# A change to a kernel

A Trainium2 kernel in Tile. Each change is traced through the code before it is run; then its result is given, and at the end why.

## The inputs

From the reference program:

~~~python
D_MODEL = 1024
BATCH = 1
SEQ = 256
DEPTH = 2
D_FF = 2816
NORM_EPS = 1e-5
CONV_W = 3
HEAD_SIZE = 64
N_HEADS = D_MODEL // HEAD_SIZE
D_DECAY_LORA = 64
D_AAA_LORA = 64
D_MV_LORA = 32
D_GATE_LORA = 160
GN_EPS = 64e-5
N_MIX = 6
N_CONV = (DEPTH + 1) // 2
N_RWKV = DEPTH // 2
N_VRES = max(N_RWKV - 1, 0)
kernel_name = "hybrid_shortconv_rwkv7_macaron"
_drawn_inputs = setup_inputs
def setup_inputs(seed: int = 0) -> dict:
    key = jax.random.key(seed)
    ks = iter(jax.random.split(key, 40))
    nrm = lambda shape, scale: jax.random.normal(next(ks), shape, jnp.float32) * scale
    uni = lambda shape, lo, hi: jax.random.uniform(next(ks), shape, jnp.float32, lo, hi)
    D, F, H, N = D_MODEL, D_FF, N_HEADS, HEAD_SIZE
    R = N_RWKV
    return {
        "x": nrm((BATCH, SEQ, D), 1.0),
        "norm_g": 1.0 + nrm((DEPTH, 3, D), 0.02),
        "final_g": 1.0 + nrm((D,), 0.02),
        "ffn_w_gu": nrm((DEPTH, 2, D, 2 * F), D ** -0.5),
        "ffn_w_d": nrm((DEPTH, 2, F, D), F ** -0.5),
        "conv_w_in": nrm((N_CONV, D, 3 * D), D ** -0.5),
        "conv_w": nrm((N_CONV, CONV_W, D), CONV_W ** -0.5),
        "conv_w_out": nrm((N_CONV, D, D), D ** -0.5),
        "rwkv_mu": uni((R, N_MIX, D), 0.0, 1.0),
        "rwkv_w_rkv": nrm((R, 3, D, D), D ** -0.5),
        "rwkv_w0": uni((R, D), -5.0, 1.0),
        "rwkv_w1": nrm((R, D, D_DECAY_LORA), D ** -0.5),
        "rwkv_w2": nrm((R, D_DECAY_LORA, D), 0.1 * D_DECAY_LORA ** -0.5),
        "rwkv_a0": nrm((R, D), 0.1),
        "rwkv_a1": nrm((R, D, D_AAA_LORA), D ** -0.5),
        "rwkv_a2": nrm((R, D_AAA_LORA, D), 0.1 * D_AAA_LORA ** -0.5),
        "rwkv_g1": nrm((R, D, D_GATE_LORA), D ** -0.5),
        "rwkv_g2": nrm((R, D_GATE_LORA, D), D_GATE_LORA ** -0.5),
        "rwkv_k_k": 0.85 + nrm((R, D), 0.02),
        "rwkv_k_a": 1.0 + nrm((R, D), 0.02),
        "rwkv_r_k": nrm((R, H, N), 0.1),
        "rwkv_ln_w": 1.0 + nrm((R, D), 0.02),
        "rwkv_ln_b": nrm((R, D), 0.02),
        "rwkv_w_o": nrm((R, D, D), D ** -0.5),
        "rwkv_v0": 1.0 + nrm((N_VRES, D), 0.1),
        "rwkv_v1": nrm((N_VRES, D, D_MV_LORA), D ** -0.5),
        "rwkv_v2": nrm((N_VRES, D_MV_LORA, D), 0.1 * D_MV_LORA ** -0.5),
    }
def setup_inputs(seed=0):
    import zlib
    import numpy as np
    out = dict(_drawn_inputs(seed))
    spreads = {}
    factors = {'final_g': 21.532,
     'rwkv_w1': 8.0,
     'rwkv_w2': 8.0,
     'rwkv_a0': 2.925,
     'rwkv_a1': 4.096,
     'rwkv_a2': 3.281,
     'rwkv_k_k': 200.0,
     'rwkv_k_a': 6.442,
     'rwkv_ln_w': 58.918,
     'rwkv_ln_b': 61.254}
    for name, (base, spread) in spreads.items():
        noise = np.random.default_rng([zlib.crc32(name.encode()), seed]).standard_normal(out[name].shape)
        drawn = base * np.exp(spread * noise) if base else spread * noise
        out[name] = __import__('jax').numpy.asarray(drawn.astype(out[name].dtype))
    for name, factor in factors.items():
        out[name] = (out[name] * factor).astype(out[name].dtype)
    return out
~~~

## The kernel

This version passes the check below. Parts that the changes do not touch are left out, as marked.

~~~python
from collections import deque
from contextlib import ExitStack, contextmanager, nullcontext
from types import SimpleNamespace
import concourse.bass as bass
import concourse.tile as tile
from concourse import mybir
from concourse._compat import with_exitstack
from concourse.masks import make_identity
F32 = mybir.dt.float32
F32R = mybir.dt.float32r
AF = mybir.ActivationFunctionType
ALU = mybir.AluOpType
AX = mybir.AxisListType
T = 256
D = 1024
F = 2816
H = 16
KT = D // 128
FT = F // 128
KAPPA = 0.6065306597126334
class Trunk:
    def __init__(self, ctx, tc, bufs):
        self.tc, self.nc = tc, tc.nc
        nc = tc.nc
        self.const = ctx.enter_context(tc.tile_pool(name="const", bufs=1))
        self.rwp = ctx.enter_context(tc.tile_pool(name="rwp", bufs=1))
        self.front = ctx.enter_context(tc.tile_pool(name="front", bufs=1))
# ... lines 28 to 34 stand in the diff
        self.x = self.const.tile([128, 2, D], F32, name="x")
        self.nhalf = self.fixed_cols(8)
        nc.gpsimd.memset(self.nhalf, -0.5)
    def load(self, dst, src):
        return self.tc.keep_in_program_order(self.nc.sync.dma_start(dst, src))
    def mm(self, out, lhsT, rhs):
        self.tc.keep_in_program_order(self.nc.tensor.matmul(out, lhsT, rhs, start=True, stop=True))
    def tp(self, out, in_):
        self.tc.keep_in_program_order(self.nc.tensor.transpose(out=out, in_=in_, identity=self.ident))
    def fixed_cols(self, n):
        c0 = self.fixed_used
        self.fixed_used += n
        return self.fixed[:, c0:c0 + n]
    @contextmanager
    def wide_weights(self):
        with self.tc.tile_pool(name="wp", bufs=1, reuse_waits="tile") as self.wp:
            yield
    @contextmanager
    def banks(self, **bufs):
        with self.tc.tile_pool(name="ps", bufs=1, space=bass.MemoryType.PSUM, reuse_waits="tile") as ps:
            self.ps, self.bank_bufs = ps, bufs
            self.mm_tags = deque(bufs)
            yield
    def bank(self, tag, name=None):
        return self.ps.tile([128, 512], F32, tag=tag, name=name or tag, bufs=self.bank_bufs[tag])
    def mm_bank(self, name):
        self.mm_tags.rotate(-1)
        return self.bank(self.mm_tags[-1], name)
    def tr_bank(self, name):
        return self.trp.tile([128, 512], F32, tag="tr", name=name, bufs=2)
    def weights(self, src, shape, name, between=()):
        nc = self.nc
        raw = self.wp.tile(shape, F32, tag="raw", name="raw_" + name, bufs=self.raw_bufs)
        hi = self.wp.tile(shape, F32R, tag="whi", name="hi_" + name, bufs=self.hi_bufs)
        lo = self.wp.tile(shape, F32R, tag="wlo", name="lo_" + name, bufs=self.lo_bufs)
        n = shape[1] // (len(between) + 1)
        for i in range(len(between) + 1):
            ks = slice(i * n, i * n + n)
            if isinstance(src, tuple):
                self.load(raw[:, ks, 0], src[0][:, ks])
                self.load(raw[:, ks, 1], src[1][:, ks])
            else:
                self.load(raw[:, ks], src[:, ks])
            if i < len(between):
                between[i]()
            nc.scalar.copy(hi[:, ks], raw[:, ks])
            nc.vector.tensor_tensor(lo[:, ks], raw[:, ks], hi[:, ks].bitcast(F32), ALU.subtract)
        return hi, lo
    def product(self, out, xh, xl, wh, wl, start, stop, keep=lambda z: z):
        mm = self.nc.tensor.matmul
        keep(mm(out, xh, wh, start=start, stop=False))
        keep(mm(out, xh, wl, start=False, stop=False))
        keep(mm(out, xl, wh, start=False, stop=stop))
    def split(self, hi, lo, src, keep=lambda z: z):
        keep(self.nc.scalar.copy(hi, src))
        keep(self.nc.vector.tensor_tensor(lo, src, hi.bitcast(F32), ALU.subtract))
    def wide(self, shape, name, tag="xg", bufs=3):
        return self.front.tile(shape, F32, name=name, tag=tag, bufs=bufs)
    def bcast_row(self, row, name):
        g = self.wide([128, D], name, "g", 2)
        for h in range(2):
            hs = slice(h * 512, h * 512 + 512)
            self.load(g[:, hs], row[hs].partition_broadcast(128))
        return g
    def halves(self, t):
        nc, pool = self.nc, self.front
        junk = self.wide([128, D], "junk")
# ... lines 102 to 113 left out
    def norm_T(self, g_row, first=None):
# ... lines 115 to 119 left out
        def step(t, h):
# ... lines 121 to 125 left out
            def post():
                pt = self.tr_bank(f"xT{t}{h}")
# ... lines 128 to 171 left out
    def project_out(self, ah, al, kt, w, alpha, groups, step, out, kc=2):
# ... lines 173 to 176 left out
        for n in groups:
            ws = [self.weights(w[(k0 + kc * i) * 128:(k0 + kc * i + kc) * 128, :].rearrange("(k p) n -> p k n", p=128),
                               [128, kc, D], "o") for i in range(n)]
            last = k0 + kc * n == kt
# ... lines 181 to 204 left out
    def ffn_weights(self, w_gu, c=0, kh=0, between=()):
        wv = w_gu.rearrange("(k p) f -> p k f", p=128)
        return self.weights(tuple(wv[:, 4 * kh:4 * kh + 4, u * F + c * 256:u * F + c * 256 + 256] for u in range(2)),
                            [128, 4, 2, 256], "gu", between)
    def conv_weights(self, w_in, c=0, kh=0):
        wv = w_in.rearrange("(k p) f -> p k f", p=128)[:, 4 * kh:4 * kh + 4]
# ... lines 211 to 223 left out
        for kh in range(2):
# ... lines 225 to 233 left out
    def ffn(self, normed, w_gu, w_d, follow):
        nc, tc = self.nc, self.tc
        with tc.tile_pool(name="ffn", bufs=1, side="right", reuse_waits="tile") as pool, \
# ... lines 237 to 242 left out
            for c in range(FT // 2):
                ps = (normed.ps if normed.ps and c == 0 else
                      self.inner(normed, "gu", lambda c, kh: self.ffn_weights(w_gu, c, kh), c))
                pt = self.tr_bank("aT").rearrange("p (j t) -> p j t", j=2)
# ... lines 247 to 260 left out
    def conv(self, normed, w_in, cw, w_out, follow):
        nc, tc = self.nc, self.tc
        with tc.tile_pool(name="conv", bufs=1, reuse_waits="tile") as pool, self.banks(mm=6):
# ... lines 264 to 268 left out
            for c in range(4):
                ps = project(c)
                pt = self.tr_bank("zT").rearrange("p (j t) -> p j t", j=2)
                for t in range(2):
# ... lines 273 to 276 left out
                    for j in range(2):
                        nc.tensor.transpose(out=pt[:, j, t * 128:t * 128 + 128], in_=z[:, j * 128:(j + 1) * 128],
                                            identity=self.ident)
                for j in range(2):
                    k = 2 * c + j
                    nc.vector.tensor_scalar(cT[:, k], pt[:, j], cw[:, 2, k:k + 1], None, op0=ALU.mult)
                    nc.vector.scalar_tensor_tensor(cT[:, k, 1:], pt[:, j, :T - 1], cw[:, 1, k:k + 1], cT[:, k, 1:],
                                                   ALU.mult, ALU.add)
                    nc.vector.scalar_tensor_tensor(cT[:, k, 2:], pt[:, j, :T - 2], cw[:, 0, k:k + 1], cT[:, k, 2:],
                                                   ALU.mult, ALU.add)
            for c in range(2):
                ps = project(4 + c)
                b = pool.tile([128, 2, 512], F32, name="b", tag="b", bufs=2)
                for t in range(2):
                    nc.scalar.activation(b[:, t], ps[t], AF.Copy, scale=rstd[t])
                for i in range(2):
                    pt = self.tr_bank("bT").rearrange("p (j t) -> p j t", j=2)
                    for t in range(2):
                        for j in range(2):
                            jj = 2 * i + j
                            nc.tensor.transpose(out=pt[:, j, t * 128:t * 128 + 128],
                                                in_=b[:, t, jj * 128:jj * 128 + 128], identity=self.ident)
                    ks = slice(4 * c + 2 * i, 4 * c + 2 * i + 2)
                    u = pool.tile([128, 2, T], F32, name="u", tag="u", bufs=2)
                    nc.vector.tensor_tensor(u, pt, cT[:, ks], ALU.mult)
# ... lines 302 to 305 left out
    def channel_vectors(self, rows, src_list):
        nc = self.nc
        v = self.const.tile([rows, 128], F32, name="cvec")
        r0 = 0
        for src in src_list:
            s = src.rearrange("m (k p) -> (m k) p", p=128)
            self.load(v[r0:r0 + s.shape[0]], s)
            r0 += s.shape[0]
        pt = self.tr_bank("cvT")
        nc.tensor.transpose(out=pt[:, :rows], in_=v, identity=self.ident[:rows, :rows])
        vT = self.fixed_cols(rows)
        nc.vector.tensor_copy(vT, pt[:, :rows])
        return vT
    def wkv_constants(self):
        nc = self.nc
        sel = nc.gpsimd.affine_select
        def tri(op):
            m = self.fixed_cols(64)
            nc.gpsimd.memset(m, 1.0)
            for e in range(2):
                r = slice(64 * e, 64 * e + 64)
                sel(out=m[r], in_=m[r], pattern=[[1, 64]], base=0, channel_multiplier=-1, compare_op=op, fill=0.0)
            return m
        self.masks = self.fixed[:, self.fixed_used:self.fixed_used + 128]
        self.strict = tri(ALU.is_gt)
        self.incl = tri(ALU.is_ge)
        self.lev = {}
        for l in (1, 2, 4, 8, 16):
            self.lev[l] = m = self.fixed_cols(64)
            nc.gpsimd.memset(m, 0.0)
            for e in range(2):
                r = slice(64 * e, 64 * e + 64)
                v = m[r].rearrange("p (b h r) -> p b h r", h=2, r=l)[:, :, 0]
                nc.gpsimd.memset(v, 1.0)
                nb = 32 // l
                sel(out=v, in_=v, pattern=[[-2 * l, nb], [0, l]], base=-l, channel_multiplier=1,
                    compare_op=ALU.is_ge, fill=0.0)
                sel(out=v, in_=v, pattern=[[2 * l, nb], [0, l]], base=2 * l - 1, channel_multiplier=-1,
                    compare_op=ALU.is_ge, fill=0.0)
                sel(out=m[r], in_=m[r], pattern=[[-1, 64]], base=0, channel_multiplier=1,
# ... lines 346 to 351 stand in the diff
            r = slice(64 * e, 64 * e + 64)
            nc.gpsimd.tensor_copy(self.cum[r, r], self.incl[r])
    def wkv_static(self, pool):
        nc = self.nc
        self.xfix, self.p32 = [], []
        for i in range(2):
            xfix = pool.tile([128, 4, 64], F32, name=f"xfix{i}")
            p32 = pool.tile([128, 4, 64], F32, name=f"p32{i}")
            for z in (xfix, p32):
                for e in range(2):
                    r = slice(64 * e, 64 * e + 64)
                    nc.gpsimd.tensor_copy(z[r], self.ident[r, r].unsqueeze(1).broadcast_to([64, 4, 64]))
            self.xfix.append(xfix)
            self.p32.append(p32)
# ... lines 366 to 438 stand in the diff
    def wkv_chunk(self, pool, u, c, first, nxt, y):
        nc = self.nc
        ar, bkt, br, tt, hvu, pc = u["ar"], u["bkt"], u["br"], u["tt"], u["hvu"][c], u["pc"][:, :, c]
        if first:
            for e in range(2):
                nc.gpsimd.memset(hvu[64 * e:64 * e + 64, :, e], 0.0)
        ps = self.bank("ch").rearrange("p (i q m) -> p i q m", i=4, q=2)
        both = [(p, e, slice(64 * e, 64 * e + 64), slice(64 - 64 * e, 128 - 64 * e)) for p in range(2) for e in range(2)]
        halves = both[0:2]
        for p, e, re, ro in both:
# ... lines 449 to 454 stand in the diff
            hp = pool.tile([128, 2, 64], F32, name="hp", bufs=1)
            for _, e, re, ro in halves:
                nc.gpsimd.tensor_tensor(hp[re], hvu[re, :, e], pc[re].unsqueeze(2).broadcast_to([64, 2, 64]), ALU.mult)
# ... lines 458 to 463 stand in the diff
            nc.scalar.copy(self.tokens(y, c, e), ps[ro, 2])
        yield
        if nxt is not None:
            for p, e, re, ro in both:
# ... lines 468 to 473 stand in the diff
                    nc.vector.tensor_scalar(nxt[re, p, e], ps[re, 3, p], pc[re, p:p + 1], None, op0=ALU.mult)
                else:
                    nc.vector.scalar_tensor_tensor(nxt[re, p, e], ps[re, 3, p], pc[re, p:p + 1], hp[re, p], ALU.mult,
                                                   ALU.add)
        for _, e, re, ro in halves:
# ... lines 479 to 495 stand in the diff
        out = []
        for k0 in range(0, KT, 4):
            w = self.rwp.tile([128, 4, 128], F32, tag="raw", name="wa1", bufs=4)
            for i, src in enumerate((w1, a1)):
                self.load(w[:, :, 64 * i:64 * i + 64],
                          src[k0 * 128:k0 * 128 + 512].rearrange("(k p) n -> p k n", p=128))
            prev = self.rwp.tile([128, 4, 128], F32, tag="whi", name="wprev", bufs=5)
            here = self.rwp.tile([128, 4, 128], F32, tag="wlo", name="where", bufs=5)
            for i in range(2):
                for k in range(4):
                    cs = slice(64 * i, 64 * i + 64)
                    nc.gpsimd.tensor_scalar(prev[:, k, cs], w[:, k, cs], mu[:, 3 + i, k0 + k:k0 + k + 1], None,
                                            op0=ALU.mult)
            nc.gpsimd.tensor_tensor(here, w, prev, ALU.subtract)
            out.append((here, prev))
        return out
    def rwkv(self, normed, mu, wa1, prm, follow, w_gu, ctx):
        nc, tc = self.nc, self.tc
        with tc.tile_pool(name="rwkv", bufs=1, side="right", reuse_waits="tile") as cp:
            xs = {n: [cp.tile([128, KT, T], F32R, name=f"x{n}{p}") for p in "hl"] for n in "rv"}
            xs["k"] = [self.front.tile([128, KT, T], F32R, name="x" + p) for p in "hl"]
# ... lines 517 to 530 stand in the diff
            lora = []
            for n in "wa":
                lT = cp.tile([65, T], F32, name=n + "T")
                nc.vector.memset(lT[64:65], 1.0)
                o = cp.tile([65, D], F32, name=n + "2")
                lora.append((lT, o))
            krv = {}
            def project(q, n, bank, keep=lambda z: z):
                w = prm["w_rkv"]["rkv".index(n)]
                xh, xl = xs[n]
                at = {}
                def run(k0, ws):
                    if k0 == 0:
                        at["ps"] = self.bank(bank).rearrange("p (t n) -> p t n", t=2)
                    (wh, wl), = ws
                    for t in range(2):
                        ts = slice(t * 128, t * 128 + 128)
                        for k in range(k0, k0 + 2):
                            self.product(at["ps"][:, t], xh[:, k, ts], xl[:, k, ts], wh[:, k - k0], wl[:, k - k0],
                                         k == 0 and t == 0, k == KT - 1 and t == 1, keep)
                    if k0 == KT - 2:
                        krv[q, n] = cp.tile([128, 2, 256], F32, name="p" + n, bufs=3 if n == "v" else 2)
                        nc.scalar.copy(krv[q, n], at["ps"])
                return [([w[k0 * 128:k0 * 128 + 256, q * 256:q * 256 + 256]], lambda ws, k0=k0: run(k0, ws))
                        for k0 in range(0, KT, 2)]
            with tc.tile_pool(name="rwkvA", bufs=1, reuse_waits="tile") as pool, self.banks(mm=6):
                P = [p for q in (1, 2, 3) for n in "krv" for p in project(q, n, "pj", self.tc.keep_in_program_order)]
                loaded = {}
                def ahead():
                    for i in range(4):
                        loaded[i] = [self.narrow(P[i][0][0], "n")]
                self.rwkv_inputs(pool, normed.xn, mu, wa1, prm, xs, lora, gT, project, row_loads, ahead)
                with tc.issue_after(self.last_rs.ins):
                    self.wkv_static(cp)
            first = []
            def first_weights():
                wv = w_gu.rearrange("(k p) f -> p k f", p=128)
                for kh in range(2):
                    hi, lo = (cp.tile([128, 4, 2, 256], F32R, name=f"w{kh}{p}", tag=f"x{'rv'[kh]}{p}") for p in "hl")
# ... lines 570 to 578 stand in the diff
                                      first_weights(), first)
        return out
    def rwkv_inputs(self, pool, xn, mu, wa1, prm, xs, lora, gT, project, row_loads, ahead):
        nc = self.nc
        hT = pool.tile([128, KT, T + 1], F32, name="hT")
        nc.vector.memset(hT[:, :, 0:1], 0.0)
        wa = self.mm_bank("wa")
        for t in range(2):
            for h in range(2):
                pt = self.tr_bank("hT")
                for j in range(4):
                    nc.tensor.transpose(out=pt[:, j * 128:(j + 1) * 128],
                                        in_=xn[t][:, h * 512 + j * 128:h * 512 + (j + 1) * 128], identity=self.ident)
                nc.scalar.copy(hT[:, 4 * h:4 * h + 4, 1 + t * 128:129 + t * 128],
                               pt.rearrange("p (k t) -> p k t", k=4))
            for k in range(KT):
                for i, w in enumerate(wa1[k // 4]):
# ... lines 596 to 599 left out
        nc.scalar.copy(lora[1][0][0:64], wa[64:128, 0:T])
        h0 = hT[:, :, 1:T + 1]
        xx = pool.tile([128, KT, T], F32, name="xx")
        for t in range(2):
            ts = slice(t * 128, t * 128 + 128)
            nc.vector.tensor_tensor(xx[:, :, ts], hT[:, :, ts], h0[:, :, ts], ALU.subtract)
        def mix(i, k0, n):
            m = pool.tile([128, n, T], F32, name="xs", bufs=3)
            for k in range(k0, k0 + n):
                nc.vector.scalar_tensor_tensor(m[:, k - k0], xx[:, k], mu[:, i, k:k + 1], h0[:, k],
                                               ALU.mult, ALU.add)
# ... lines 611 to 615 left out
        def lora_in(i, w, outs):
            n = w.shape[1]
            ws = pool.tile([128, KT, n], F32, name=f"l{i}")
            self.load(ws, w.rearrange("(k p) n -> p k n", p=128))
            ps = [self.mm_bank("l") for _ in outs]
# ... lines 621 to 630 left out
            for z, o in zip(ps, outs):
                self.tc.keep_in_program_order(nc.scalar.activation(o, z[:o.shape[0], 0:T], AF.Tanh, scale=0.5))
                nc.vector.tensor_scalar(o, o, 0.5, 0.5, op0=ALU.mult, op1=ALU.add)
        mix_split(1, "k")
        for src, run in project(0, "k", "mm"):
            run([self.narrow(z, "k", True) for z in src])
        for i, n in enumerate("wa"):
            self.load(lora[i][1][0:64], prm[n + "2"])
            self.load(lora[i][1][64:65], prm[n + "0"])
        row_loads()
        mix_split(0, "r")
        for src, run in project(0, "r", "mm"):
            run([self.narrow(z, "r", True) for z in src])
        mix_split(2, "v")
        for src, run in project(0, "v", "mm"):
            run([self.narrow(z, "v", True) for z in src])
        lora_in(5, prm["g1"], [gT[:, 0], gT[0:32, 1]])
        for j in range(1, 4):
            nc.gpsimd.tensor_copy(gT[32 * j:32 * j + 32, 1], gT[0:32, 1])
    def rwkv_heads(self, pool, prm, krv, lora, gT, g2, rows, row_tile, P, loaded, follow,
                   first_weights, first):
        nc = self.nc
        tt = nc.vector.tensor_tensor
        hd = lambda z: z.rearrange("p (h j) -> p h j", j=64)
        bc = lambda z: z.unsqueeze(2).broadcast_to([128, 4, 64])
        T2 = lambda name, b=1: pool.tile([128, 256], F32, name=name, bufs=b)
        s4 = lambda name, b=2: pool.tile([128, 4], F32, name=name, bufs=b)
        us, o = [], {}
        keep = self.tc.keep_in_program_order
# ... lines 660 to 667 stand in the diff
            P, iP, PP, kk, b, am, rt = (T2(i) for i in ("P", "iP", "PP", "kk", "b", "am", "rt"))
            sa = pool.tile([128, 2, 256], F32, name="sa")
# ... lines 670 to 694 stand in the diff
            nc.vector.scalar_tensor_tensor(am, a, 1.0, rows[q, "k_a"], ALU.subtract, ALU.mult)
            nc.vector.scalar_tensor_tensor(am, am, 1.0, k, ALU.add, ALU.mult)
# ... lines 697 to 720 stand in the diff
            u["y"] = T2("y", 2)
            for c in range(2):
                nxt = u["hvu"][1] if c == 0 else us[n + 1]["hvu"][0] if n % 2 == 0 else None
                yield from self.wkv_chunk(pool, u, c, n % 2 == 0 and c == 0, nxt, u["y"])
        def finish(n):
            q, t = divmod(n, 2)
            ts, cs = slice(t * 128, t * 128 + 128), slice(q * 256, q * 256 + 256)
            u, v, y = us[n], krv[q, "v"][:, t], us[n]["y"]
            s1, s2, rn = s4("s1"), s4("s2"), s4("rn4b")
            bv = T2("bv")
# ... lines 731 to 742 stand in the diff
            qs = slice(32 * q, 32 * q + 32)
            keep(nc.tensor.matmul(gp, gT[:, 0, ts], g2[0][:, cs], start=True, stop=False))
            keep(nc.tensor.matmul(gp, gT[qs, 1, ts], g2[1][qs], start=False, stop=True))
            tt(hd(y), hd(y), bc(rn), ALU.mult)
# ... lines 747 to 752 stand in the diff
            pt = self.bank("fin", "oT").rearrange("p (k t) -> p k t", k=4)[:, 0:2]
            for j in range(2):
                self.tp(pt[:, j], y[:, j * 128:(j + 1) * 128])
            self.split(o[q][0][:, :, ts], o[q][1][:, :, ts], pt)
            yield
        def out_steps(q, order, banks=("pj",), step=None):
            ws = {}
            def run(t, h, new):
                if new:
                    ws[h] = new
                ts, hs = slice(t * 128, t * 128 + 128), slice(h * 512, h * 512 + 512)
                ps = self.bank(banks[h % len(banks)])
                oh, ol = o[q]
                for n, (wh, wl) in enumerate(ws[h]):
                    for j in range(2):
                        self.product(ps[:, n * 256:n * 256 + 256], oh[:, j, ts], ol[:, j, ts], wh[:, j], wl[:, j],
                                     j + n == 0, j + n == 2, keep)
                tt(self.x[:, t, hs], self.x[:, t, hs], ps, ALU.add)
                if step:
                    posts.append(step(t, h))
            src = lambda h: [prm["w_o"][q * 256:q * 256 + 256, n * 256:n * 256 + 256] for n in (2 * h, 2 * h + 1)]
            return [(src(h) if t == 0 else [], lambda new, t=t, h=h: run(t, h, new)) for t, h in order]
        by_h, by_t = [(0, 0), (1, 0), (0, 1), (1, 1)], [(0, 0), (0, 1), (1, 0), (1, 1)]
        O = [out_steps(q, by_h) for q in range(3)]
        counts = [10, 5, 4, 4, 5, 5, 4, 4, 3, 4]
        step, after = follow()
# ... lines 779 to 825 stand in the diff
        inner(0, 6, 7)
        post()
        post()
        inner(1, 0, 1, 2, 3)
        inner(1, 4, 5, 6, 7)
        self.mm_tags = deque(("ch", "fin", "pj", "pj", "G", "xr"))
        return after
@with_exitstack
def trunk_kernel(ctx: ExitStack, tc: tile.TileContext, x, norm_g, final_g, ffn_w_gu, ffn_w_d, conv_w_in, conv_w,
                 conv_w_out, mu, w_rkv, w0, w1, w2, a0, a1, a2, g1, g2, k_k, k_a, r_k, ln_w, ln_b, w_o, out):
    k = Trunk(ctx, tc, (3, 3, 3))
    fw = lambda i, j: lambda: k.ffn_weights(ffn_w_gu[i, j])
    def load_x(t, h):
        hs = slice(h * 512, h * 512 + 512)
        k.load(k.x[:, t, hs], x[0, t * 128:t * 128 + 128, hs])
    load_x(0, 0)
    step, n = k.norm_T(norm_g[0, 0])
    with k.wide_weights():
        step(0, 0)()
        n.ready.append(k.ffn_weights(ffn_w_gu[0, 0], between=(lambda: load_x(0, 1), lambda: load_x(1, 0), lambda: load_x(1, 1))))
# ... lines 846 to 854 left out
    n = k.rwkv(n, cv[:, 0:6], wa1, dict(
        w_rkv=w_rkv[0], w0=w0, w2=w2[0], a0=a0, a2=a2[0], g1=g1[0], g2=g2[0],
        k_k=k_k[0], k_a=k_a[0], r_k=r_k[0].rearrange("h j -> (h j)"), ln_w=ln_w[0], ln_b=ln_b[0], w_o=w_o[0]),
# ... lines 858 to 863 left out
def kernel(**inputs):
    import numpy as np
    import concourse.bacc as bacc
    from concourse.bass_utils import run_bass_kernel_spmd
    nc = bacc.Bacc("TRN2", target_bir_lowering=False, num_devices=1)
    arrays, args = {}, []
    for name in _INS:
        a = np.ascontiguousarray(inputs[name])
        arrays[f"in_{name}_dram"] = a
        args.append(nc.dram_tensor(f"in_{name}_dram", a.shape, mybir.dt.from_np(a.dtype), kind="ExternalInput").ap())
    args.append(nc.dram_tensor("out_0_dram", (1, T, D), F32, kind="ExternalOutput").ap())
# ... lines 875 to 878 left out
~~~

## The check

Each version is built for the chip and then run in the instruction-level simulator with its race detector on. The run must end, and the outputs must be finite and agree with the reference within bounds. A version can fail by a data race, a semaphore race, a deadlock, NaN or inf, wrong values, a read of memory that it has not written, or a refusal by the build. The simulator fills memory that was never written with NaN and refuses most reads of bytes that still belong to an earlier tile. Tile gives a tile its slot at its first write; tiles of one tag take their slots in the order in which the code first writes them, while other ready work may be reordered; a deadlock over slots is found when the kernel is built.

## Change 1, to the kernel above

~~~diff
--- before.py
+++ after.py
@@ -28,7 +28,7 @@
         self.trp = ctx.enter_context(tc.tile_pool(name="trp", bufs=2, space=bass.MemoryType.PSUM))
         self.turn = False
         self.raw_bufs, self.hi_bufs, self.lo_bufs = bufs
-        self.fixed = self.const.tile([128, 914], F32, name="fixed")
+        self.fixed = self.const.tile([128, 1426], F32, name="fixed")
         self.fixed_used = 0
         self.ident = self.fixed_cols(128)
         make_identity(nc, self.ident)
@@ -346,6 +346,13 @@
                     compare_op=ALU.not_equal, fill=1.0)
         self.lev1T = self.fixed_cols(64)
         nc.vector.transpose(self.lev1T, self.lev[1])
+        self.lev2 = {}
+        for l in (2, 4, 8, 16):
+            self.lev2[l] = m = self.fixed_cols(128).rearrange("p (e m) -> p e m", e=2)
+            nc.gpsimd.memset(m, 0.0)
+            for e in range(2):
+                r = slice(64 * e, 64 * e + 64)
+                nc.gpsimd.tensor_copy(m[r, e], self.lev[l][r])
         self.cum = self.fixed_cols(128)
         nc.gpsimd.memset(self.cum, 0.0)
         for e in range(2):
@@ -366,73 +373,52 @@
     @staticmethod
     def tokens(z, c, e):
         return z[64 * c:64 * c + 64].rearrange("p (q e j) -> p q e j", e=2, j=64)[:, :, e]
-    def wkv_products(self, pool, u, par, at, bt, kt, rt):
-        nc = self.nc
-        x0 = self.xfix[par]
-        ar = u["ar"] = pool.tile([128, 2, 2, 2, 2, 64], F32, name="ar", bufs=3)
-        bkt = u["bkt"] = pool.tile([128, 2, 2, 2, 64], F32, name="bkt", bufs=3)
-        br = u["br"] = pool.tile([128, 2, 2, 64], F32, name="br", bufs=3)
-        bk = pool.tile([128, 2, 2, 2, 64], F32, name="bk")
-        for i, pair in enumerate(((at, rt), (bt, kt))):
-            pt = self.tr_bank("wT").rearrange("p (i q t) -> p i q t", i=2, q=2)
-            for j, src in enumerate(pair):
-                for p in range(2):
-                    self.tp(pt[:, j, p], src[:, p * 128:p * 128 + 128])
-            pv = pt.rearrange("p i q (c s) -> p i c q s", c=2)
-            for j in range(2):
-                for e in range(2):
-                    r = slice(64 * e, 64 * e + 64)
-                    nc.scalar.copy(ar[r, :, :, e, j] if i == 0 else bk[r, :, :, j ^ e], pv[r, j])
-            yield
-        f = lambda z: z.rearrange("p c q t -> p (c q) t")
-        for e in range(2):
-            re, ro = slice(64 * e, 64 * e + 64), slice(64 - 64 * e, 128 - 64 * e)
-            g = (self.tr_bank("G1") if e else self.bank("G")).rearrange("p (c q s t) -> p c q s t", c=2, q=2, s=2)
-            for c in range(2):
-                for p in range(2):
-                    self.mm(g[:, c, p], bk[re, c, p], ar[re, c, p, e])
-            by4 = lambda m, n=64: m.unsqueeze(1).broadcast_to([64, 4, n])
-            nc.vector.copy_predicated(x0[re], by4(self.strict[re]).bitcast(mybir.dt.uint32), f(g[re, :, :, 0]))
-            nc.vector.tensor_tensor(ar[ro, :, :, e].rearrange("p c q s t -> p (c q) (s t)"),
-                                    g[ro].rearrange("p c q s t -> p (c q) (s t)"), by4(self.masks[ro], 128), ALU.mult)
-            nc.vector.tensor_tensor(f(br[re]), f(g[re, :, :, 1]), by4(self.incl[re]), ALU.mult)
-            if e:
-                for c in range(2):
-                    for e in range(2):
-                        re, ro = slice(64 * e, 64 * e + 64), slice(64 - 64 * e, 128 - 64 * e)
-                        nc.scalar.copy(bkt[re, c, :, e], self.tokens(bt, c, e))
-                        nc.scalar.copy(bkt[ro, c, :, e], self.tokens(kt, c, e))
-        yield
     def wkv_inverse(self, pool, u, par):
         nc = self.nc
         x0, p32 = self.xfix[par], self.p32[par]
         all4 = lambda m: m.unsqueeze(1).broadcast_to([128, 4, 64])
-        for l in (1, 2, 4, 8, 16, 32):
+        src = None
+        def ready(l):
             old = x0 if l == 1 else src[:, :, 1]
+            xr = pool.tile([128, 4, 2, 64], F32, name=f"xr{par}", bufs=1) if l > 1 else None
+            if l > 2:
+                n = 2 if l < 32 else 1
+                nc.scalar.copy(xr[:, :, 0:n], src[:, :, 0:n])
+            elif l == 2:
+                nc.gpsimd.tensor_tensor(xr[:, :, 0], x0, all4(self.lev1T), ALU.mult)
+                nc.scalar.copy(xr[:, :, 1], src[:, :, 1])
             if l < 32:
                 pb = pool.tile([128, 4, 64], F32, name=f"pb{par}", bufs=1)
                 nc.vector.transpose(pb, old)
-                nc.vector.tensor_tensor(pb, pb, all4(self.lev[l]), ALU.mult)
+                if l == 1:
+                    nc.vector.tensor_tensor(pb, pb, all4(self.lev[l]), ALU.mult)
+                else:
+                    pd = pool.tile([128, 4, 2, 64], F32, name=f"pd{par}", bufs=1)
+                    nc.vector.tensor_tensor(pd, pb.unsqueeze(2).broadcast_to([128, 4, 2, 64]),
+                                            self.lev2[l].unsqueeze(1).broadcast_to([128, 4, 2, 64]), ALU.mult)
+                    pb = pd
             else:
                 pb = p32
                 for e in range(2):
                     lo, hi = slice(64 * e, 64 * e + 32), slice(64 * e + 32, 64 * e + 64)
                     nc.vector.transpose(pb[hi, :, 0:32], old[lo, :, 32:64])
+            return pb, xr
+        pb, xr = ready(1)
+        for l in (1, 2, 4, 8, 16, 32):
             i0, i1 = 0 if l > 1 else 1, 2 if l < 32 else 1
-            if l > 1:
-                xr = pool.tile([128, 4, 2, 64], F32, name=f"xr{par}", bufs=1)
-                if l == 2:
-                    nc.gpsimd.tensor_tensor(xr[:, :, 0], x0, all4(self.lev1T), ALU.mult)
-                    nc.scalar.copy(xr[:, :, 1], src[:, :, 1])
-                else:
-                    nc.scalar.copy(xr[:, :, 0:i1], src[:, :, 0:i1])
             src = self.bank("xr").rearrange("p (q i m) -> p q i m", q=4, i=2)
             for q in range(4):
+                if 1 < l < 32:
+                    self.mm(src[:, q], pb[:, q].rearrange("p e m -> p (e m)"), xr[:, q])
+                    continue
                 for e in range(2):
                     re = slice(64 * e, 64 * e + 64)
                     rhs = x0[re, q].unsqueeze(1) if l == 1 else xr[re, q, 0:i1]
                     self.mm(src[re, q, i0:i1], pb[re, q], rhs)
-            if l == 32:
+            yield
+            if l < 32:
+                pb, xr = ready(2 * l)
+            else:
                 u["tt"] = pool.tile([128, 2, 2, 64], F32, name="tt", bufs=2)
                 nc.scalar.copy(u["tt"].rearrange("p c q m -> p (c q) m"), src[:, :, 0])
             yield
@@ -449,6 +435,7 @@
             self.mm(ps[re, 0, p], ar[:, c, p, e, 0], hvu[:, p, e])
         for p, e, re, ro in both:
             self.mm(ps[ro, 2, p], ar[:, c, p, e, 1], hvu[:, p, e])
+        yield
         rc = pool.tile([128, 2, 64], F32, name="rc", bufs=1)
         nc.scalar.copy(rc, ps[:, 0])
         if nxt is not None and not first:
@@ -458,6 +445,7 @@
         yield
         for p, e, re, ro in both:
             self.mm(ps[re, 1, p], tt[re, c, p], rc[re, p])
+        yield
         for _, e, re, ro in halves:
             (nc.vector.tensor_copy, nc.scalar.copy)[e](hvu[re, :, e], ps[re, 1])
         for _, e, re, ro in halves:
@@ -468,6 +456,7 @@
                 self.mm(ps[re, 3, p], bkt[:, c, p, e], hvu[:, p, e])
         for p, e, re, ro in both:
             self.mm(ps[ro, 0, p], br[re, c, p], hvu[re, p, e])
+        yield
         if nxt is not None:
             for p, e, re, ro in both:
                 if first:
@@ -479,17 +468,21 @@
             yv = self.tokens(y, c, e)
             nc.vector.tensor_tensor(yv, ps[ro, 0], yv, ALU.add)
         yield
-    def narrow_split(self, src, name, hi, lo, either=False):
-        nc = self.nc
+    def narrow_load(self, src, name):
         raw = self.rwp.tile([128, 2, 256], F32, tag="raw", name="raw_" + name, bufs=4)
         self.load(raw, src)
+        return raw
+    def narrow_split(self, raw, hi, lo, either=False):
+        nc = self.nc
         nc.scalar.copy(hi, raw)
         self.turn = either and not self.turn
         (nc.vector if self.turn else nc.gpsimd).tensor_tensor(lo, raw, hi.bitcast(F32), ALU.subtract)
+    def narrow_parts(self, name):
+        return [self.rwp.tile([128, 2, 256], F32R, tag=tag, name=p + name, bufs=5)
+                for tag, p in (("whi", "hi_"), ("wlo", "lo_"))]
     def narrow(self, src, name, either=False):
-        hi, lo = (self.rwp.tile([128, 2, 256], F32R, tag=tag, name=p + name, bufs=5)
-                  for tag, p in (("whi", "hi_"), ("wlo", "lo_")))
-        self.narrow_split(src.rearrange("(k p) n -> p k n", p=128), name, hi, lo, either)
+        hi, lo = self.narrow_parts(name)
+        self.narrow_split(self.narrow_load(src.rearrange("(k p) n -> p k n", p=128), name), hi, lo, either)
         return hi, lo
     def mixed_lora(self, mu, w1, a1):
         nc = self.nc
@@ -517,14 +510,14 @@
             gT = cp.tile([128, 2, T], F32, name="gT")
             g2 = self.wide([128, D], "g2a", "g", 2), cp.tile([128, 256], F32, name="g2b")
             rows = {}
-            def row_tile(q):
-                for names in (("k_k", "k_a", "r_k"), ("ln_w", "ln_b")):
-                    tl = self.wide([128, len(names), 256], "rows")
-                    for i, n in enumerate(names):
-                        self.load(tl[:, i], prm[n][q * 256:q * 256 + 256].partition_broadcast(128))
-                        rows[q, n] = tl[:, i]
+            def row_tile(q, *names):
+                tl = self.wide([128, len(names), 256], "rows")
+                for i, n in enumerate(names):
+                    self.load(tl[:, i], prm[n][q * 256:q * 256 + 256].partition_broadcast(128))
+                    rows[q, n] = tl[:, i]
             def row_loads():
-                row_tile(0)
+                row_tile(0, "k_k", "k_a", "r_k")
+                row_tile(0, "ln_w", "ln_b")
                 self.load(g2[0], prm["g2"][0:128])
                 for j in range(4):
                     self.load(g2[1][32 * j:32 * j + 32], prm["g2"][128:160, 256 * j:256 * j + 256])
@@ -570,9 +563,7 @@
                     first.append((hi, lo))
                     for k in (0, 2):
                         for u in range(2):
-                            self.narrow_split(wv[:, 4 * kh + k:4 * kh + k + 2, u * F:u * F + 256], "f",
-                                              hi[:, k:k + 2, u], lo[:, k:k + 2, u])
-                            yield
+                            yield wv[:, 4 * kh + k:4 * kh + k + 2, u * F:u * F + 256], hi[:, k:k + 2, u], lo[:, k:k + 2, u]
             ctx.enter_context(self.banks(G=1, xr=1, ch=1, fin=1, pj=2))
             with tc.tile_pool(name="rwkvB", bufs=1, reuse_waits="tile") as pool:
                 out = self.rwkv_heads(pool, prm, krv, lora, gT, g2, rows, row_tile, P, loaded, follow,
@@ -660,8 +651,6 @@
         def front(n):
             q, t = divmod(n, 2)
             ts, cs = slice(t * 128, t * 128 + 128), slice(q * 256, q * 256 + 256)
-            if t == 0 and q > 0:
-                row_tile(q)
             u = dict(bon=s4("bon", 4), hvu=[])
             us.append(u)
             k, r = (krv[q, i][:, t] for i in "kr")
@@ -670,25 +659,44 @@
             z = self.tr_bank("z").rearrange("p (i n) -> p i n", i=2)
             for i, (lT, w2) in enumerate(lora):
                 self.mm(z[:, i], lT[:, ts], w2[:, cs])
+            nc.gpsimd.tensor_tensor(kk, k, rows[q, "k_k"], ALU.mult)
             nc.scalar.activation(sa, z, AF.Tanh, scale=0.5)
+            yield
             nc.vector.tensor_scalar(sa, sa, 0.5, 0.5, op0=ALU.mult, op1=ALU.add)
             s, a = sa[:, 0], sa[:, 1]
-            tt(kk, k, rows[q, "k_k"], ALU.mult)
             nc.scalar.activation(b, kk, AF.Square)
+            yield
+            cp = self.tr_bank("cum")
+            self.mm(cp[:, 0:256], self.cum, s)
             ss, rn = s4("ss4"), s4("rn4")
             nc.vector.tensor_reduce(ss, hd(b), AX.X, ALU.add)
             nc.vector.tensor_scalar(ss, ss, 1e-24, None, op0=ALU.max)
             nc.gpsimd.tensor_tensor(rn, ss, self.nhalf[:, 0:4], ALU.pow)
-            yield
-            cp = self.tr_bank("cum")
-            self.mm(cp[:, 0:256], self.cum, s)
             nc.scalar.activation(P, cp[:, 0:256], AF.Exp, scale=-KAPPA)
             tt(PP, cp[:, 0:256], s, ALU.subtract)
+            nc.scalar.activation(iP, cp[:, 0:256], AF.Exp, scale=KAPPA)
+            yield
             nc.scalar.activation(PP, PP, AF.Exp, scale=-KAPPA)
-            nc.scalar.activation(iP, cp[:, 0:256], AF.Exp, scale=KAPPA)
             tt(rt, r, P, ALU.mult)
             tt(hd(kk), hd(kk), bc(rn), ALU.mult)
+            yield
             nc.vector.scalar_tensor_tensor(PP, kk, -1.0, PP, ALU.mult, ALU.mult)
+            x0 = self.xfix[n % 2]
+            ar = u["ar"] = pool.tile([128, 2, 2, 2, 2, 64], F32, name="ar", bufs=3)
+            bkt = u["bkt"] = pool.tile([128, 2, 2, 2, 64], F32, name="bkt", bufs=3)
+            br = u["br"] = pool.tile([128, 2, 2, 64], F32, name="br", bufs=3)
+            bk = pool.tile([128, 2, 2, 2, 64], F32, name="bk")
+            def transposed(pair, put):
+                pt = self.tr_bank("wT").rearrange("p (i q t) -> p i q t", i=2, q=2)
+                for j, src in enumerate(pair):
+                    for p in range(2):
+                        self.tp(pt[:, j, p], src[:, p * 128:p * 128 + 128])
+                pv = pt.rearrange("p i q (c s) -> p i c q s", c=2)
+                for j in range(2):
+                    for e in range(2):
+                        re = slice(64 * e, 64 * e + 64)
+                        nc.scalar.copy(put(re, e, j), pv[re, j])
+            transposed((PP, rt), lambda re, e, j: ar[re, :, :, e, j])
             yield
             tt(b, kk, a, ALU.mult)
             tt(b, b, iP, ALU.mult)
@@ -697,24 +705,44 @@
             tt(iP, am, iP, ALU.mult)
             nc.gpsimd.tensor_tensor(am, r, am, ALU.mult)
             nc.gpsimd.tensor_tensor(am, am, rows[q, "r_k"], ALU.mult)
-            nc.vector.tensor_reduce(u["bon"], hd(am), AX.X, ALU.add)
-            yield from self.wkv_products(pool, u, n % 2, PP, b, iP, rt)
+            yield
+            transposed((b, iP), lambda re, e, j: bk[re, :, :, j ^ e])
+            yield
+            yield
+            f = lambda z: z.rearrange("p c q t -> p (c q) t")
+            by4 = lambda m, n=64: m.unsqueeze(1).broadcast_to([64, 4, n])
+            for e in range(2):
+                re, ro = slice(64 * e, 64 * e + 64), slice(64 - 64 * e, 128 - 64 * e)
+                g = (self.tr_bank("G1") if e else self.bank("G")).rearrange("p (c q s t) -> p c q s t", c=2, q=2, s=2)
+                for c in range(2):
+                    for p in range(2):
+                        self.mm(g[:, c, p], bk[re, c, p], ar[re, c, p, e])
+                nc.vector.copy_predicated(x0[re], by4(self.strict[re]).bitcast(mybir.dt.uint32), f(g[re, :, :, 0]))
+                if e == 0:
+                    yield
+                nc.vector.tensor_tensor(ar[ro, :, :, e].rearrange("p c q s t -> p (c q) (s t)"),
+                                        g[ro].rearrange("p c q s t -> p (c q) (s t)"), by4(self.masks[ro], 128), ALU.mult)
+                nc.vector.tensor_tensor(f(br[re]), f(g[re, :, :, 1]), by4(self.incl[re]), ALU.mult)
+                for c in range(2):
+                    nc.scalar.copy(bkt[re, c, :, e], self.tokens(b, c, e))
+                    nc.scalar.copy(bkt[ro, c, :, e], self.tokens(iP, c, e))
+                yield
             cp = self.bank("fin", "PT")[:, 0:256]
             for p in range(2):
                 self.tp(cp[:, p * 128:p * 128 + 128], P[:, p * 128:p * 128 + 128])
             u["pc"] = s4("pc", 3).rearrange("p (q c) -> p q c", q=2)
             nc.scalar.copy(u["pc"], cp.rearrange("p (q c s) -> p q c s", q=2, c=2)[:, :, :, 63])
+            nc.vector.tensor_reduce(u["bon"], hd(am), AX.X, ALU.add)
             yield
         def inverse(n):
             q, t = divmod(n, 2)
             for i, _ in enumerate(self.wkv_inverse(pool, us[n], n % 2)):
-                if i == 2:
-                    v = krv[q, "v"][:, t]
-                    for c in range(2):
-                        h = pool.tile([128, 2, 2, 64], F32, name="hvu", bufs=6)
-                        for e in range(2):
-                            nc.scalar.copy(h[64 - 64 * e:128 - 64 * e, :, e], self.tokens(v, c, e))
-                        us[n]["hvu"].append(h)
+                if i in (5, 7):
+                    c = i // 2 - 2
+                    h = pool.tile([128, 2, 2, 64], F32, name="hvu", bufs=6)
+                    for e in range(2):
+                        nc.scalar.copy(h[64 - 64 * e:128 - 64 * e, :, e], self.tokens(krv[q, "v"][:, t], c, e))
+                    us[n]["hvu"].append(h)
                 yield
         def chain(n):
             u = us[n]
@@ -731,12 +759,16 @@
             nc.vector.tensor_reduce(s1, hd(y), AX.X, ALU.add)
             nc.vector.tensor_scalar(s1, s1, 1.0 / 64, None, op0=ALU.mult)
             tt(hd(y), hd(y), bc(s1), ALU.subtract)
+            yield
             nc.scalar.activation(bv, y, AF.Square)
+            yield
             nc.vector.tensor_reduce(s2, hd(bv), AX.X, ALU.add)
             nc.vector.tensor_scalar(s2, s2, 1.0 / 64, 64e-5, op0=ALU.mult, op1=ALU.add)
             nc.gpsimd.tensor_tensor(rn, s2, self.nhalf[:, 0:4], ALU.pow)
             nc.gpsimd.tensor_tensor(hd(bv), hd(v), bc(u["bon"]), ALU.mult)
             nc.gpsimd.tensor_tensor(bv, bv, rows[q, "ln_b"], ALU.add)
+            yield
+            yield
             yield
             yield
             gp = self.bank("fin", "g")[:, 0:256]
@@ -747,6 +779,7 @@
             tt(y, y, rows[q, "ln_w"], ALU.mult)
             tt(y, y, bv, ALU.add)
             tt(y, y, gp, ALU.mult)
+            yield
             yield
             if t == 0:
                 o[q] = [pool.tile([128, 2, T], F32R, name="o" + p, bufs=2) for p in "hl"]
@@ -779,47 +812,65 @@
         posts = deque()
         tail = out_steps(3, by_t, step=step)
         todo = deque(P + O[0] + O[1] + O[2] + tail)
-        sources = deque((i, z) for i, (src, _) in enumerate(todo) for z in src if i >= len(loaded))
+        rows_of = lambda z: z.rearrange("(k p) n -> p k n", p=128)
+        sources = deque((i, rows_of(z), None, None) for i, (src, _) in enumerate(todo) for z in src if i >= len(loaded))
         done = [0, len(loaded)]
-        def feed():
-            while sources and done[1] < 4:
-                i, z = sources.popleft()
-                loaded.setdefault(i, []).append(self.narrow(z, "n"))
-                done[1] += 1
+        raws = deque()
+        def feed(beat):
+            while raws and raws[0][0] < beat and (raws[0][3] is not None or done[1] < 5):
+                _, i, raw, hi, lo = raws.popleft()
+                if hi is None:
+                    hi, lo = self.narrow_parts("n")
+                    loaded.setdefault(i, []).append((hi, lo))
+                    done[1] += 1
+                self.narrow_split(raw, hi, lo)
+            while len(raws) < 4 and sources:
+                i, src, hi, lo = sources.popleft()
+                raws.append((beat, i, self.narrow_load(src, "n"), hi, lo))
+                if i == len(P) + 2 and hi is None:
+                    sources.extendleft(reversed([(i, *z) for z in first_weights]))
         def filler():
             i = done[0]
             src, run = todo.popleft()
             run(loaded.pop(i, []))
             done[0] += 1
-            done[1] -= len(src)
-            feed()
-        for n in range(-2, 8):
-            parts = [inverse(n + 1) if 0 <= n + 1 < 8 else None, chain(n) if 0 <= n < 8 else None,
-                     front(n + 2) if n + 2 < 8 else None, finish(n - 1) if 0 <= n - 1 < 8 else None]
-            fill = counts[n + 2]
-            for beat in range(6):
-                for p in parts:
-                    if p is not None:
-                        next(p, None)
-                for _ in range((beat + 1) * fill // 6 - beat * fill // 6):
-                    filler()
-                if n == 6 or n == 5 and beat > 1:
-                    next(first_weights, None)
+            done[1] -= (2, 1, 0)[len(src)]
+        every = lambda n, fill: range((n + 1) * fill // 6 - n * fill // 6)
+        feed(-13)
+        with self.tc.manual_schedule(engines={mybir.EngineType.Activation, mybir.EngineType.DVE}):
+            for n in range(-2, 8):
+                inv, ch, fr, fi = (g if 0 <= m < 8 else iter(())
+                                   for m, g in ((n + 1, inverse(n + 1)), (n, chain(n)), (n + 2, front(n + 2)),
+                                                (n - 1, finish(n - 1))))
+                for beat in range(6):
+                    for g in (inv, ch, inv, ch, fr, fi, fr, fi):
+                        next(g, None)
+                    for _ in every(beat, counts[n + 2]):
+                        filler()
+                    feed(6 * n + beat)
+                if n % 2 and -1 <= n < 5:
+                    row_tile((n + 3) // 2, "k_k", "k_a", "r_k")
+                if n % 2 == 0 and n > 0:
+                    row_tile(n // 2, "ln_w", "ln_b")
         after.ps = [self.bank(tag, f"gu{t}") for t, tag in enumerate(("G", "xr"))]
         def inner(t, *ks):
             self.inner_part(after, after.ps[t], first[ks[0] // 4], t, ks, keep)
         post = lambda: posts.popleft()()
         last = finish(7)
-        next(last)
+        for _ in range(3):
+            next(last)
+        while sources or raws:
+            feed(99)
         while len(todo) > 2:
             filler()
-        next(last)
-        next(last)
+        for _ in range(4):
+            next(last)
         post()
         post()
         inner(0, 0, 1)
         inner(0, 2, 3)
-        next(last)
+        for _ in range(2):
+            next(last)
         inner(0, 4, 5)
         filler()
         filler()
~~~

### Trace

1. The hunks, in order.
 - `fixed` grows from 914 to 1426 columns.
 - `lev2` adds four [128,2,64] masks on gpsimd.
 - `wkv_products` is inlined into `front`. `wkv_inverse` gets `ready(l)`, the tile `pd{par}` and block-diagonal matmuls on bank "xr".
 - `wkv_chunk` gains three yields.
 - `narrow_load` is separated from `narrow_split`, and `narrow_parts` from `narrow` (tags "raw" 4 bufs, "whi"/"wlo" 5).
 - `row_tile` takes names and loads in pieces (tag "xg", 3 bufs).
 - `first_weights` now yields (src, hi, lo), with tags "xrh", "xrl", "xvh", "xvl".
 - `front`, `inverse` and `finish` change their yields. `feed` takes a beat, and the main loop sits in `manual_schedule` for Activation and DVE.

2. Is `fixed` large enough? Four masks of 128 columns are 512, and 914 + 512 = 1426. The growth is exact. Each `m` is memset whole, then `tensor_copy(m[r, e], self.lev[l][r])` reads masks already built, so nothing in it is unwritten.

3. Does the block-diagonal product equal the old pair? `pd[p,q,e,m]` is `pb[p,q,m]` times a mask that is zero outside half e. With `lhsT` [128,128], output row 64e+m sums only half e of `xr`. For l = 2, 4, 8, 16 both planes of `xr` are written in full before: gpsimd and ACT at l=2, `n = 2` after that. For l=32, n=1 and the matmul reads `0:i1` = 0:1. The closure `src` is the tile of the previous level at each `ready(2 * l)`. Values hold.

4. Do the generators finish in 12 calls? Inverse has 6 levels × 2 yields = 12. A chunk has 6 yields, so a chain has 12. Front: five up to the first `transposed`, one after `am`, two after the second `transposed`, two for e=0, one for e=1, one at the end, 12 in all. `hvu` is appended at i=5 and 7, giving c = 0 and 1. The chain's seventh call reads `us[n + 1]["hvu"][0]`, after inverse's sixth call. Order holds. `finish(7)` has 9 yields against 3+4+2 calls.

5. Are rows loaded before use? n = -1, 1, 3 load k rows for q = 1, 2, 3, and fronts 2, 4, 6 run at n = 0, 2, 4. n = 2, 4, 6 load ln rows, used by finish(2), (4), (6) at n = 3, 5, 7. On "xg", k2 comes after the last user of k0 (front(1)), ln1 after finish(1), and k3 after front(5) for k2. At each load the code has already issued every user of some slot.

6. Does `feed` keep "whi"/"wlo" within 5? `done[1]` starts at 4 and a split needs `done[1] < 5`. `(2, 1, 0)[len(src)]` frees an out_steps pair at its second reader. Beat -12: filler 0, count 3, splits of 4 and 5, count 5. Afterwards each P filler frees one and one is split, so after f fillers entries up to f+4 are split and four more are in `raws`. No filler here meets a missing weight.

7. When does `first_weights` enter? `if i == len(P) + 2 and hi is None` fires as the first source of entry 38 is loaded. Sources 4 to 35 are single, 36 has two, so this is ordinal 38, loaded at f+8 = 38, f = 30. Fillers by the end of n = -2, -1, 0, 1, 2 are 10, 15, 19, 23, 28. For n=3 (count 5: 0,1,1,1,1,1) f = 30 falls at beat 20. The eight items f0 to f7 go to the front of `sources`.

8. The following beats by hand.
 - Beats 21, 22, 23 run fillers 30, 31, 32, split 35, 36a, 36b, and load f0, f1, f2. The queue is 38a, f0, f1, f2, with `done[1]` = 5.
 - Beat 24 (n=4, count 4: 0,1,1,0,1,1) has no filler. 38a is stopped by the limit.
 - Beat 25: filler 33, count 4. 38a splits, then f0, f1, f2 (beats 21 to 23 < 25). f3 to f6 are loaded with beat 25.
 - Beat 26: filler 34. The head is f3, 25 < 26, and `raws[0][3] is not None` bypasses the limit. f3, f4, f5 and f6 are all split.

9. Which bytes do these splits write? f0 to f3 are kh=0, tag "xrh"/"xrl"; the last reader of `xs["r"]` is P entry 31 (q=3: k 24-27, r 28-31, v 32-35), already issued. f4 is the first of kh=1, tag `f"x{'rv'[kh]}{p}"` = "xvh"/"xvl". Those are the names of `xs["v"]` in the same pool `cp`, `bufs=1`. Entry 35 is `project(3, "v")` with k0=6 and reads `xh[:, k, ts], xl[:, k, ts]` of that pair. At beat 26 only entries 0 to 34 are issued; entry 35 comes at beat 28. So `nc.scalar.copy(hi, raw)` for f4 is the first write of a tile whose slot is still held until entry 35 has run.

10. Can the scheduler run entry 35 first? Its matmuls carry `self.tc.keep_in_program_order`, passed as `keep` to `project`, and so do `mm`'s. At beat 27 the second inverse call issues `nc.scalar.copy(xr[:, :, 0:n], src[:, :, 0:n])` on Activation, after f4's copy, and Activation follows the written order under `manual_schedule`. Beat 28's inverse matmuls read that `xr` and precede entry 35, since fillers follow the generators within a beat. The circle: f4's copy waits for the slot; the slot waits for entry 35; entry 35 waits behind the beat-28 matmuls; those wait for an Activation copy behind f4's. The removed gate `n == 6 or n == 5 and beat > 1` had held this work back until 37 or more fillers were issued.

11. Remaining places. "raw" stays within 4 by `len(raws) < 4`. `ar`, `bkt`, `br` and `pc` have three live generations in 3 bufs; `tt` two in 2. The new gpsimd multiply for `kk` reads SBUF only, so it is legal there. `copy_predicated` and the transposes have operands of the old kind.

12. The circle of step 10 does not depend on timing: it is fixed by the traced order and the one-slot tags. Since release depends on all accessors, the slot is not handed over early, so stale data is not the form it takes. The forecast is a deadlock over the "xvh" slot, met when the kernel is built.

Verdict before the run: it deadlocks (chance of passing: 4 in 100).

### Result

The version deadlocked.

~~~text
DeadlockException: Deadlock detected!
Tile w1h_6985 (needed by I-7347, InstTensorCopy from kernel.py::477) is waiting for a slot of tag 'xvh' of pool 'rwkv' (bufs=1); all of that tag's slots are held by xvh_4763.
Tile raw_n_7355 (needed by I-7356, InstDMACopy from kernel.py::39) is waiting for a slot of tag 'raw' of pool 'rwp' (bufs=4); all of that tag's slots are held by raw_n_7278, raw_n_7280, raw_n_7282, raw_n_7353.
If the tiles on a line above must be live at the same time, raise bufs= for their tag or give some of them another tag.
  line 926, in kernel: with tile.TileContext(nc, schedule_with_timeline_sim=True) as tc:
~~~

## Trying a fix

Steps 9 and 10 found it: w1h_6985 is f4's tile, and I-7347 its first write, held up by xvh_4763, which entry 35 still reads. Raw_n_7353 is among the raw buffers stuck behind it. A repair can keep these splits until all entries of P are issued.

~~~diff
--- before.py
+++ after.py
@@ -818,5 +818,5 @@
         raws = deque()
         def feed(beat):
-            while raws and raws[0][0] < beat and (raws[0][3] is not None or done[1] < 5):
+            while raws and raws[0][0] < beat and (done[1] < 5 if raws[0][3] is None else done[0] >= len(P)):
                 _, i, raw, hi, lo = raws.popleft()
                 if hi is None:
~~~

Entry 35 runs at beat 28, so f0 to f3 split there and f4 to f7 at beat 29, after every reader of both old pairs. The new risk is starvation of 38b, queued behind them: it splits at beat 30, before filler 38 at beat 32, and the limit of 5 holds. The new gate does not hold up the closing loop, since 36 entries are long issued. A fault elsewhere that the deadlock hid remains possible. Chance of passing: 87 in 100.

The patched version passed the check.

The run confirms that the slot cycle is gone and that filler 38 finds its weights; the patched version was not run on a chip. The patch cures the fault. It holds f0 to f3 longer than their slots ask, since the last reader of `xs["r"]` is entry 31, so it gives up their splits at beats 25 and 26 and delays the load of 38b. The masks, the yields and `manual_schedule` stay.

## Why change 1 failed

The rule comes from the message and the one-slot tags in the code: a tile gets its slot only once the holder's last reader has run, so its first write must not stand, on an engine held to the written order, ahead of work that this reader waits for. Before the change, `n == 6 or n == 5 and beat > 1` let the first split come only after 39 fillers, past all 36 entries of `P`.

On a chip. The build stops while the instructions are being ordered, so no program exists and nothing reaches a chip.

The trace in hindsight. The forecast was right, by the right cause. Step 9 decided it; step 10 closed the circle. Recounted and holding: 914 + 512 = 1426, 36 P entries, f = 30 at beat 20, f3 to f6 split at beat 26, entry 35 at beat 28.

Step 11 falls short in its claim that "raw" stays within 4 by `len(raws) < 4`: that bounds the deque, while a popped tile holds its slot until its split has run. The message shows a fifth tile waiting, which followed from the stuck copy.

The message settles the holder, the tag and that the build finds the deadlock. The patched version, which keeps the other lines, settles for the checker the doubts on `fixed`, `lev2`, row slots and yield counts.

To carry over. When a fixed position in a schedule is replaced by a trigger on a prefetch queue, count at that trigger which readers of a `bufs=1` slot are already written, and check whether engines held in program order put the new tile's first write ahead of the old tile's last reader or of work that this reader waits for.
